# A change to a kernel

A Trainium2 kernel in raw Bass. Each change is traced through the code before it is run; then its result is given, and at the end why.

## The inputs

From the reference program:

~~~python
D_MODEL = 1024
BATCH = 1
SEQ = 1024
DEPTH = 1
N_META = 16
ATTN_WIDTH = D_MODEL // 2
SSM_WIDTH = D_MODEL - ATTN_WIDTH
N_ATTN_HEADS = 4
QK_DIM = ATTN_WIDTH // N_ATTN_HEADS // 2
V_DIM = 2 * QK_DIM
ROT_DIM = QK_DIM // 4
ROPE_THETA = 500000.0
SSM_GROUP = 16
N_SSM_GROUPS = SSM_WIDTH // SSM_GROUP
SSM_STATE = 64
D_FF = -(-8 * D_MODEL // (3 * 256)) * 256
Q_BLOCK = 128
EPS = 1e-6
QK_COLS = N_ATTN_HEADS * QK_DIM
V_COLS = N_ATTN_HEADS * V_DIM
IN_COLS = 4 * QK_COLS + V_COLS + SSM_WIDTH
_first_inputs = first_inputs
_narrow_inputs = first_inputs
D_PLE = 256
RET_HEAD_DIM = 128
RET_WIDTH = D_MODEL // 2
RET_HEADS = RET_WIDTH // RET_HEAD_DIM
RET_CHUNK = 128
RWKV_HEAD_DIM = 64
RWKV_WIDTH = D_MODEL - RET_WIDTH
RWKV_HEADS = RWKV_WIDTH // RWKV_HEAD_DIM
DECAY_LORA = 64
AAA_LORA = 64
GATE_LORA = 128
D_FF_2 = ((8 * D_MODEL + 3 * 256 - 1) // (3 * 256)) * 256
RET_COLS = 4 * RET_WIDTH
RWKV_COLS = 3 * RWKV_WIDTH + DECAY_LORA + AAA_LORA + GATE_LORA
def setup_inputs(seed=0):
    out = dict(first_inputs(seed))
    for name, value in second_inputs(seed + 1).items():
        if name != "x":
            out[name + "_2"] = value
    return out
def setup_inputs(seed=0):
    import zlib
    import numpy as np
    out = dict(_drawn_inputs(seed))
    spreads = {}
    factors = {}
    for name, (base, spread) in spreads.items():
        noise = np.random.default_rng([zlib.crc32(name.encode()), seed]).standard_normal(out[name].shape)
        drawn = base * np.exp(spread * noise) if base else spread * noise
        out[name] = __import__('jax').numpy.asarray(drawn.astype(out[name].dtype))
    for name, factor in factors.items():
        out[name] = (out[name] * factor).astype(out[name].dtype)
    return out
~~~

## The kernel

This version passes the check below. Parts that the changes do not touch are left out, as marked.

~~~python
import math
from contextlib import ExitStack
import numpy as np
import concourse.bass as bass
from concourse import mybir
F32, F32R, BF16 = mybir.dt.float32, mybir.dt.float32r, mybir.dt.bfloat16
ACT = mybir.ActivationFunctionType
ALU = mybir.AluOpType
X_AXIS = mybir.AxisListType.X
MUL, ADD, SUB = ALU.mult, ALU.add, ALU.subtract
P = 128
D = 1024
T = 1024
META = 16
L = META + T
KT = D // P
NT = T // P
BANK = 512
FF = 2816
FT = FF // P
EPS = 1e-6
HEADS, QK, VD = 4, 64, 128
ROT, THETA = QK // 4, 500000.0
LAM_INIT = 0.8 - 0.6 * math.exp(-0.3 * 0)
GROUPS, SG, SN = 32, 16, 64
OCT = 8
NOCT = L // OCT
BLOCKS, RUN = 10, NOCT // 10
PAIRS = GROUPS // 2
GB = 8
LAGS = OCT + 1
RH, RD = 4, 128
WH, WN = 8, 64
CH = 64
RW_TILES = 14
RW_ORDER = (12, 13) + tuple(range(12))
SLOTS = 6
U_SSM, U_V, U_QK, U_GLU, U_OUT = 0, 4, 8, 16, 18
# ... lines 39 to 48 left out
AT_W = AT_ACT + 2 * KT * L * 4
AT_CONST = AT_W + 2 * SLOTS * 4096
ARENA = AT_CONST + 7168
# ... lines 52 to 54 left out
    def post(self, ins, sem):
        ins.then_inc(sem, 1)
        self.given[sem.name] = self.given.get(sem.name, 0) + 1
        return self.given[sem.name]
    def give(self, ins, sem):
        self.eng.wait_ge(sem, self.post(ins, sem))
# ... lines 61 to 63 left out
def build(nc, t):
    place = lambda name, shape, dt, at: nc.alloc_sbuf_tensor_at(name, shape, dt, offset=at)
# ... lines 66 to 73 left out
    ones = place("ones", [P, P], F32, AT_CONST + 512)
# ... lines 75 to 79 left out
    eps_col = small[:, 255:256]
    ps = nc.alloc_psum_tensor("ps", [P, 8, BANK], F32)
# ... lines 82 to 86 left out
    AT_MIX = AT_KEEP + 4352
    AT_HEADS = ARENA + 33408
    AT_PROJ = AT_HEADS + 39168
    AT_OUT = AT_PROJ + 10496
    NEAR = META + BANK
# ... lines 92 to 100 left out
    w_hi_made, w_ready, unit_done = sem("w_hi_made"), sem("w_ready"), sem("unit_done")
    act_step, dve_step = sem("act_step"), sem("dve_step")
# ... lines 103 to 113 left out
    acts, ws = (act_hi, act_lo), (w_hi, w_lo)
# ... lines 115 to 123 left out
    FAR = [("u", m, s) for m in range(4) for s in (0, 2)] + [("u", m, 1) for m in range(4)] + [("v", i, 1) for i in range(HALF, NT)] + [("qk", m, 1) for m in range(8)]
    FAR_U = 12
    FAR_PIECES = sum(1 if s == 2 else 4 for _, _, s in FAR) + 1
# ... lines 127 to 136 left out
    def far_done(n):
        kind, m, _ = FAR[n]
# ... lines 139 to 143 left out
    TB, TG, TQ = 8, 4, 2
    u_in = place("u_in", [P, GROUPS, NOCT], F32, ARENA)
    xs = place("xs", [P, 2, PAIRS, NOCT + 1], F32, ARENA + 16640)
    tables_at = {}
    at = AT_HEADS
    for name, shape in (("ssm_vec", [P, 3, PAIRS]), ("wv", [P, 24, PAIRS]), ("b_t", [P, 2, PAIRS, SG]), ("c_t", [P, 2, PAIRS, SG]), ("c_n", [P, 2, PAIRS, SG]),
                        ("bb", [P, 2, PAIRS, SG]), ("pw", [P, 2, PAIRS, LAGS]), ("d_t", [P, PAIRS, SG]), ("ca", [P, 2, 2, TQ, LAGS, SG]),
                        ("cab", [P, 2, TQ * LAGS * SG]), ("g_t", [P, 2, 2, TQ, OCT, SG]), ("g_tmp", [P, 2, TQ * OCT * SG]), ("gt_out", [P, 2, TQ, 2, P]),
                        ("kd", [SG, TG, 2 * P])):
        tables_at[name] = place(f"{name}_s", shape, F32, at)
# ... lines 154 to 166 stand in the diff
    m_t = place("m_t", [P, TG, P], F32, AT_OUT + 4384)
    factors_ready = sem("factors_ready")
    ssm_landed = sem("ssm_landed")
    ca_ready, tables_stored, g_ready, g_turned, gt_ready = sem("ca_ready"), sem("tables_stored"), sem("g_ready"), sem("g_turned"), sem("gt_ready")
    kd_psum, kd_ready, ssm_s, ssm_x, ssm_scanned = (
        sem("kd_psum"), sem("kd_ready"), sem("ssm_s"), sem("ssm_x"), sem("ssm_scanned"))
    tab_landed = sem("tab_landed")
    y_psum, y_kept, y_landed = sem("y_psum"), sem("y_kept"), sem("y_landed")
    def attention_tiles(h, at):
        pairs, keys, tiles = 2 - h, META + BANK * (h + 1), HALF * (h + 1) + 1
        tiles_at = {}
        for name, shape, dt in (("q_pair", [P, pairs, 2, BANK], F32), ("k_pair", [P, pairs, 2, keys], F32), ("v_pair", [P, pairs, tiles, 2 * VD], F32),
                                ("e_br", [P, 2, 2, keys], F32), ("a_t", [P, tiles, P], F32), ("o_n", [P, 2, VD], F32), ("o_sq", [P, VD], BF16)):
# ... lines 180 to 187 left out
    o_normed, o_turned, o_hi, o_lo = sem("o_normed"), sem("o_turned"), sem("o_hi"), sem("o_lo")
    qk_landed, v_landed = sem("qk_landed"), sem("v_landed")
    HEAD_UNITS = HEADS * HALF
    ATT_STEPS = 1 + 4 * (HEAD_UNITS + 1)
# ... lines 192 to 201 left out
    def score_rows(h, u, br):
        n = (unit_of(h, u)[1] + 1) * P + META
# ... lines 204 to 215 stand in the diff
        sem("y_hi"), sem("y_lo"), sem("glu_psum"), sem("glu_sig"), sem("glu_sq"), sem("glu_sum"), sem("glu_root"),
        sem("glu_prod"), sem("glu_hi"), sem("glu_lo"))
# ... lines 218 to 333 left out
        sem(f"rw_{name}") for name in ("mm", "dve", "act", "pool", "norm", "turn", "rooted")]
# ... lines 335 to 369 left out
                [ff_unit(f, kind, m)] if part == 0 else [] for kind, m, part in FF_CHUNKS]
# ... lines 371 to 378 stand in the diff
                    + token_starts(range(U_PLE, U_PLE + 10)) + [[]] * NORM_STEPS)
    def spread(total, n):
        return [total * (k + 1) // n - total * k // n for k in range(n)]
    def fills(norm, proj, rest):
# ... lines 383 to 411 stand in the diff
                EVENTS[phase].append(("dense", len(ORDER)))
            done += n
        assert done == len(dense) and len(mix) == len(FILLS[phase])
    ORDER += [(1, u) for chunk in dense_starts for u in chunk]
    AT = {key: pos for pos, key in enumerate(ORDER)}
# ... lines 417 to 419 left out
    def _(sp):
        for pos, (_, u) in enumerate(ORDER):
            if pos >= SLOTS:
                sp.wait_ge(unit_done, pos - SLOTS + 1)
            sp.dma_start(w_raw[:, pos % SLOTS], t["weights"][u]).then_inc(w_landed[pos % SLOTS], 16)
    @block.gpsimd
    def _(pool):
        made = [0]
        def split_to(n):
            for pos in range(made[0], min(n, len(ORDER))):
                s = pos % SLOTS
                raw = w_raw[:, s]
                pool.wait_ge(w_landed[s], 16 * (pos // SLOTS + 1))
                pool.tensor_tensor(w_hi[:, s], raw, ones[:, 0:1].to_broadcast([P, 1024]), MUL).then_inc(w_hi_made, 1)
                pool.wait_ge(w_hi_made, pos + 1)
                pool.tensor_tensor(w_lo[:, s], raw, w_hi[:, s].bitcast(F32), SUB).then_inc(w_ready, 1)
                made[0] = pos + 1
        pool_given = {}
        def give(ins, sem, value=None):
            ins.then_inc(sem, 1)
            pool_given[sem.name] = pool_given.get(sem.name, 0) + 1
            assert value in (None, pool_given[sem.name])
            pool.wait_ge(sem, pool_given[sem.name])
        def mul(out, a, b, sem=pool_step, value=None, op=MUL):
            give(pool.tensor_tensor(out, a, b, op), sem, value)
# ... lines 445 to 489 left out
        def input_factors(b):
# ... lines 491 to 497 left out
            mul(second, back(1), inp(1))
            mul(g_t[:, b % 2, 0], first, second, op=SUB)
# ... lines 500 to 511 stand in the diff
            for side, started in EVENTS[phase]:
                split_to(started + 4)
# ... lines 514 to 517 left out
    def _(act):
        tally = Tally(act)
        give, post, take = tally.give, tally.post, tally.take
        loads = [0, 0, 0]
        stores = [0, 0, 0]
        def fn(out, in_, func, **kw):
            return act.activation(out, in_, func, **kw)
# ... lines 525 to 528 left out
        def load_row(c, n, into=row):
            g, rows, r0, _ = tiles_of(c)[n]
# ... lines 531 to 540 left out
        def spills_landed(*slots):
            for r in slots:
                act.wait_ge(spilled[r], 16 * spills[r])
# ... lines 544 to 601 left out
        def project_far():
            act.wait_ge(rope_done, ROPES)
            act.dma_start(rope[:, :, 0:BANK], t["rope"][:, :, NEAR:L]).then_inc(const_landed, 16)
            for n, (kind, m, s) in enumerate(FAR):
                if kind == "qk" and m >= 2:
                    store_far(m - 2)
                if s != 2:
# ... lines 609 to 614 stand in the diff
                    c0, c1 = SPANS[s]
                    o0, o1 = {0: (META // OCT, NEAR // OCT), 1: (0, BANK // OCT), 2: (0, META // OCT)}[s]
                    src = ps[:, n % 2, 0:c1 - c0].rearrange("p (c s) -> p c s", s=OCT)
                    give(fn(u_t[:, m % 2, :, o0:o1].rearrange("p s c -> p c s"), src, ACT.Copy), proj_kept)
                    if s:
                        first, last = (0, NEAR // OCT) if s == 2 else (NEAR // OCT, NOCT)
                        spill(t["u_scratch"][m][:, :, first:last], u_t[:, m % 2, :, 0:last - first], m % 2)
                elif kind == "v":
                    spills_landed(0)
                    act.wait_ge(*far_done(n))
# ... lines 625 to 634 stand in the diff
                    give(fn(qk_raw[:, m % 2, 0:BANK], ps[:, 0, :], ACT.Copy, scale=QK ** -0.5 if m < 4 else 1.0), proj_kept)
# ... lines 636 to 642 left out
        def load_ssm():
            for dst, name in ((ssm_vec[:, :, :], "ssm_vec"), (b_t[:, :, :, :], "ssm_b"), (c_t[:, :, :, :], "ssm_c"),
                              (glu_vec, "glu_vec")):
# ... lines 646 to 651 stand in the diff
            act.dma_start(ca2[:, :, :, :, :], t["ca_scratch"][b]).then_inc(tab_landed, 16)
            for s in range(OCT):
                act.dma_start(m_t[SG * s:SG * s + SG], t["kd_scratch"][:, TG * b:TG * b + TG, SG * (OCT - s):SG * (OCT - s) + P]).then_inc(tab_landed, 16)
        def ssm():
# ... lines 656 to 659 left out
            for b in range(TB):
# ... lines 661 to 671 left out
                act.dma_start(t["gt_scratch"][b], gt_out[:, b % 2]).then_inc(tables_stored, 16)
# ... lines 673 to 678 stand in the diff
                take(ssm_s)
                for ri in range(2):
                    give(fn(xs[:, ri, q, 1:NOCT + 1], ps[:, 2 + ri, 0:TQ * NOCT].rearrange("p (q c) -> p q c", q=TQ), ACT.Copy), ssm_x if ri else act_step)
# ... lines 682 to 688 stand in the diff
                spills_landed(1)
# ... lines 690 to 707 left out
        def exponent(h, u, br):
# ... lines 709 to 714 left out
            give(fn(attn[h]["e_br"][:, v % 2, br, 0:n], score_rows(h, u, br), ACT.Exp,
                    bias=small[:, col:col + 1], accum_out=small[:, col + 2:col + 3]), s_exp)
        def attention(h):
            if h == 0:
# ... lines 719 to 721 left out
                act.wait_ge(tables_stored, 16 * 3 * TB)
# ... lines 723 to 733 left out
            for u in range(HEAD_UNITS + 1):
                v, more = HEAD_UNITS * h + u, u < HEAD_UNITS
                for step in range(4):
# ... lines 737 to 754 left out
                    if h and u == 2 * HALF and step == 2:
# ... lines 756 to 761 stand in the diff
            c0 = (META + BANK * h) // OCT
            for m in range(4):
                for j in range(8):
                    act.dma_start(y_raw[SG * j:SG * j + SG, m], y_view[:, :, 8 * m + j, c0:c0 + BANK // OCT]).then_inc(y_landed, 16)
            yield
            act.wait_ge(y_landed, 16 * 32 * (h + 1))
            whole = lambda a, m: a[:, m].rearrange("p t c -> p (t c)")
            for m in range(4):
                give(fn(whole(y_raw, m), whole(y_raw, m), ACT.Gelu), act_step)
            for m in range(4):
                give(fn(yh[:, m], whole(y_raw, m), ACT.Copy), y_hi)
            yield
            for m in range(4):
                if m % 2:
# ... lines 776 to 786 stand in the diff
                act.wait_ge(glu_prod, 4 * (2 * h + 1) + m + 1)
                give(fn(act_hi[:, 4 + m, cols].rearrange("p (c t) -> p t c", t=OCT), y_raw[:, m], ACT.Copy), glu_hi)
            yield
        def mix_product(h):
            total = (acc_dense, acc_mix)[h]
            for j in range(2):
                for uu in range(4):
                    for k in range(HALF):
# ... lines 795 to 801 left out
                        if uu == 3:
                            if k < HALF - 1:
                                act.wait_ge(mix_psum, (HALF - 1) * (2 * h + j) + k + 1)
                            else:
                                act.wait_ge(unit_done, AT[h, U_OUT + 4 * j + 3] + 1)
# ... lines 807 to 1161 left out
        def last_product(h):
# ... lines 1163 to 1167 left out
            for j in range(2):
                for uu in range(5):
                    for k in range(HALF):
                        if uu == 3:
                            if k < HALF - 1:
                                act.wait_ge(gate_psum, (HALF - 1) * (2 * h + j) + k + 1)
                            else:
                                act.wait_ge(unit_done, AT[h, U_PLE + 5 * j + 3] + 1)
# ... lines 1176 to 1179 left out
        def dense_half(h):
            yield from out_product(h)
            yield from dense_norm(3, h)
            yield from feed_forward(1, h)
            yield from dense_norm(4, h)
# ... lines 1185 to 1191 stand in the diff
            yield from mix_product(h)
            yield from mix_norm(h)
# ... lines 1194 to 1197 left out
        act.wait_ge(ssm_landed, 16 * 6)
# ... lines 1199 to 1201 left out
        projection, states = project(), ssm()
        for side in PROJ_EVENTS:
# ... lines 1204 to 1214 stand in the diff
                next(mix if side == "mix" else dense)
            for gen in (mix, dense):
                for _ in gen:
                    pass
        for _ in dense_half(1):
# ... lines 1220 to 1223 left out
    def _(pe):
        tally = Tally(pe)
        post, take = tally.post, tally.take
# ... lines 1227 to 1254 left out
        def project_far():
            pe.wait_ge(proj_kept, len(PROJ))
            pe.wait_ge(rope_done, ROPES)
            for n, (kind, m, s) in enumerate(FAR):
                free = len(PROJ) + n - (kind != "qk")
                if n:
                    pe.wait_ge(proj_kept, free)
                for part in range(1 if s == 2 else 4):
                    if kind == "u":
                        far_inputs(n, m, s, part)
                    elif kind == "v":
                        far_values(n, m, part)
                    else:
                        dense_products(AT[1, U_QK + m], ps[:, 0, :], part, half_cols(1), 3)
                        if m and part == 1:
                            rotate_far(m - 1)
                    yield
            rotate_far(7)
            yield
# ... lines 1274 to 1308 left out
        def value_product(n, i):
            if i == 0:
                pe.wait_ge(w_ready, AT[0, U_V + 3] + 1)
            rows, c0 = (META, 0) if i == NT else (P, META + P * i)
            for k in range(KT):
# ... lines 1314 to 1317 left out
                if i == NT and k % 2:
                    mm.then_inc(unit_done, 1)
# ... lines 1320 to 1327 left out
        def ssm():
            yield
            for b in range(TB):
# ... lines 1331 to 1345 left out
                for n in range(TQ):
                    for ri in range(2):
                        mm = pe.transpose(ps[:, 6 + b % 2, P * (2 * n + ri):P * (2 * n + ri) + P], g_t[:, b % 2, ri, n].rearrange("p s h -> p (s h)"), ident[:, :])
# ... lines 1349 to 1356 stand in the diff
                for ri in range(2):
                    for n in range(TQ):
# ... lines 1359 to 1362 left out
                yield
# ... lines 1364 to 1370 stand in the diff
                    pe.wait_ge(y_kept, 2 * b)
# ... lines 1372 to 1395 left out
        def turn_weights(h, u, b):
# ... lines 1397 to 1405 left out
            else:
                if v:
                    pe.wait_ge(o_lo, v)
# ... lines 1409 to 1420 left out
        def attention(h):
            yield
            if h == 0:
                pe.wait_ge(kd_ready, TB)
                pe.wait_ge(gt_ready, TB)
            pe.wait_ge(qk_landed, 16 * 4 * (2 if h == 0 else 3))
            for u in range(HEAD_UNITS + 1):
                v, more = HEAD_UNITS * h + u, u < HEAD_UNITS
                for step in range(4):
                    if more and not late(h, u) and step < 2 - narrow(h, u):
                        scores(h, u, step)
                        if narrow(h, u):
                            scores(h, u, 1)
                    if u and step == 0:
                        turn_weights(h, u - 1, 0)
                    if u and step == 1:
                        for b in range(1, len(key_batches(unit_of(h, u - 1)[1])) + 1):
                            turn_weights(h, u - 1, b)
                    if u and step == 2:
                        if u == 1:
                            pe.wait_ge(v_landed, 16 * 2 * (2 if h == 0 else 3))
                        if h and u == 2 * HALF + 1:
                            pe.wait_ge(v_landed, 16 * 2 * 4)
                        weigh_values(h, u - 1)
                    if u and step == 3:
                        pe.wait_ge(o_normed, v)
                        post(pe.transpose(ps[:, 7, VD:2 * VD], attn[h]["o_n"][:, (v - 1) % 2], ident[:, :]), o_turned)
                    if late(h, u) and step >= 2:
                        if h and u == 2 * HALF and step == 2:
                            pe.wait_ge(qk_landed, 16 * 4 * 4)
                        if step == 2:
                            pe.wait_ge(at_ready, TURNS[v])
# ... lines 1453 to 1474 stand in the diff
        def mix_product(h):
            if h:
                pe.wait_ge(down_added, 2 * HALF * (FT // 2))
            else:
                pe.wait_ge(y_kept, 2 * TB)
                pe.wait_ge(proj_kept, len(PROJ) + len(FAR))
                pe.wait_ge(rope_done, ROPES + 8)
            for j in range(2):
                for uu in range(4):
                    if j == 0:
                        pe.wait_ge(*((o_lo, HEAD_UNITS * (h + 1)) if uu < 2 else (glu_lo, 4 * (h + 1))))
# ... lines 1486 to 1491 stand in the diff
            pe.wait_ge(mix_kept, 2 * HALF * (h + 1))
            yield from turn_rows(1, h)
        def turn_rows(c, h):
            gx, gt_ = rows_before(c, h), turns_before(c, h)
            for step in range(NORM_STEPS):
# ... lines 1497 to 1503 left out
                    post(mm, dense_turned)
# ... lines 1505 to 1511 stand in the diff
            yield from mix_product(h)
            yield from mix_norm(h)
            yield from feed_forward(0, h)
        def dense_products(pos, out, part, x, last):
            s = pos % SLOTS
            if part == 0:
                pe.wait_ge(w_ready, pos + 1)
# ... lines 1519 to 1521 left out
            if part == last:
                mm.then_inc(unit_done, 1)
# ... lines 1524 to 1535 left out
        def down(f, h, q, n):
            e = 2 * f + h
            k, j, done = n // 2, n % 2, 2 * HALF * (FT // 2 * e + q) + n
            if n == 0:
                pe.wait_ge(w_ready, AT[h, ff_unit(f, "down", 2 * q + 1)] + 1)
                pe.wait_ge(ff_lo, FT * e + 2 * q + 2)
            if done >= 2:
                pe.wait_ge(down_added, done - 1)
# ... lines 1544 to 1896 left out
        projection, states = project(), ssm()
        for side in PROJ_EVENTS:
# ... lines 1899 to 1909 stand in the diff
                next(mix if side == "mix" else dense)
# ... lines 1911 to 1913 left out
        for _ in dense_half(1):
            pass
    @block.vector
    def _(dve):
        tally = Tally(dve)
        give, post, take = tally.give, tally.post, tally.take
        def tt(out, a, b, op, signal=dve_step):
            give(dve.tensor_tensor(out, a, b, op), signal)
        def ts(out, a, s0, op0, s1=None, op1=None, signal=dve_step):
            give(dve.tensor_scalar(out, a, s0, s1, op0) if op1 is None else dve.tensor_scalar(out, a, s0, s1, op0, op1), signal)
        def stt(out, a, s, b, op0, op1, signal=dve_step):
            give(dve.scalar_tensor_tensor(out=out, in0=a, scalar=s, in1=b, op0=op0, op1=op1), signal)
        def inverse(out, a, signal=dve_step):
            give(dve.reciprocal(out, a), signal)
        def first_norm():
            tiles = tiles_of(0)
            dve.wait_ge(gain_landed, 16)
            for step in range(len(tiles) + 2):
                if 1 <= step <= len(tiles):
                    g, rows, _, _ = tiles[step - 1]
# ... lines 1934 to 1966 left out
        def project_far():
            for kind, m, s in FAR:
                if s != 2:
                    yield
                    yield
                if kind == "qk" and m:
                    rope_far(m - 1)
                if s != 2:
                    yield
                yield
            rope_far(7)
            yield
# ... lines 1979 to 2021 left out
        def attention(h):
            yield
            for u in range(HEAD_UNITS + 1):
                v, more = HEAD_UNITS * h + u, u < HEAD_UNITS
                for step in range(4):
                    if step == 0 and u and late(h, u - 1):
                        difference(h, u - 1)
                    if more and not late(h, u) and step < 2 - narrow(h, u):
                        row_maximum(h, u, step)
                        if narrow(h, u):
                            row_maximum(h, u, 1)
                    if step == 0 and u >= 2:
                        output_low(h, u - 2)
                    if u and step == 0:
                        keep_turned(h, u - 1, 0)
                    if u and step == 1:
                        for b in range(1, len(key_batches(unit_of(h, u - 1)[1])) + 1):
                            keep_turned(h, u - 1, b)
                    if more and step == 2 and not late(h, u):
                        difference(h, u)
                    if u and step == 3:
                        take(o_root)
                        r = small[:, 160 + (v - 1) % 2:161 + (v - 1) % 2]
                        stt(attn[h]["o_n"][:, (v - 1) % 2], ps[:, 7, 0:VD], r, sub_gain[:, :], MUL, MUL, o_normed)
                    if late(h, u) and step >= 2:
                        row_maximum(h, u, step - 2)
                    if u == HEAD_UNITS and step == 3:
                        output_low(h, u - 1)
                    yield
# ... lines 2051 to 2064 left out
        def discretise():
# ... lines 2066 to 2108 left out
            for n in (1, 2, 4):
                tmp = cab[:, :, 0:PAIRS * n].rearrange("p a (q h) -> p a q h", h=n)
# ... lines 2111 to 2116 left out
        def both_ways(table, power, signal):
            for ri in range(2):
                give(dve.tensor_copy(table[:, 0, ri], power[:, 0]), dve_step)
            ts(table[:, 1, 0], power[:, 1], -1.0, MUL)
            give(dve.tensor_copy(table[:, 1, 1], power[:, 1]), signal)
        def build_factors(b):
# ... lines 2123 to 2128 left out
            one, two = [cab[:, n].rearrange("p (q l h) -> p q l h", q=TQ, l=LAGS) for n in range(2)]
# ... lines 2130 to 2134 left out
            tt(ca[:, b % 2, 1], one, two, ADD, ca_ready)
        def run_powers():
# ... lines 2137 to 2178 stand in the diff
            build_factors(1)
            yield
# ... lines 2181 to 2184 left out
            for b in range(TB):
                yield
# ... lines 2187 to 2205 stand in the diff
                take(y_hi)
                tt(yl[:, m], whole(y_raw, m), yh[:, m].bitcast(F32), SUB, y_lo)
            yield
            for m in range(4):
# ... lines 2210 to 2215 stand in the diff
            for m in range(4):
                y = whole(y_raw, m)
                stt(y, y, glu_vec[:, 4 + m:5 + m], rinv[:, :], MUL, MUL, glu_prod)
            cols = slice(META + BANK * h, META + BANK * h + BANK)
            for m in range(4):
                take(glu_hi)
                turned = lambda a: a[:, 4 + m, cols].rearrange("p (c t) -> p t c", t=OCT)
                tt(turned(act_lo), y_raw[:, m], turned(act_hi).bitcast(F32), SUB, glu_lo)
            yield
# ... lines 2225 to 2244 left out
        def low_dense(h, k):
            take(dense_hi)
            for b in range(2):
                where = (slice(None), slice(4 * b, 4 * b + 4), tok_cols(HALF * h + k))
# ... lines 2249 to 2255 stand in the diff
            for n in range(8 * HALF):
                yield
            yield from mix_norm(h)
            yield from feed_forward(0, h)
        def residual_half(h):
# ... lines 2261 to 2263 left out
            for step in range(NORM_STEPS):
# ... lines 2265 to 2275 left out
                if step >= 2:
                    g, _, _, c0 = tiles[step - 2]
# ... lines 2278 to 2582 left out
        def last_product(h):
            take(p_hi_made)
            tt(p_parts[1][:, :, :], p_raw[:, :, :], p_parts[0][:, :, :].bitcast(F32), SUB, p_ready)
            for j in range(2):
                for uu in range(5):
                    for k in range(HALF):
                        if uu == 4:
# ... lines 2590 to 2592 left out
                            else:
                                dve.wait_ge(unit_done, AT[h, U_PLE + 5 * j + 4] + 1)
# ... lines 2595 to 2609 left out
        projection, states = project(), ssm()
        for side in PROJ_EVENTS:
# ... lines 2612 to 2622 stand in the diff
                next(mix if side == "mix" else dense)
# ... lines 2624 to 2626 left out
        for _ in dense_half(1):
            pass
    ctx.close()
def declare(nc, arrays):
    t = {k: nc.dram_tensor(k, a.shape, mybir.dt.from_np(a.dtype), kind="ExternalInput").ap() for k, a in arrays.items()}
    scratch = {"res": (T, D), "u_scratch": (4, P, OCT, NOCT), "qk_scratch": (8, P, L), "v_scratch": (NT + 1, P, HEADS * VD), "ca_scratch": (8, P, 2, 2, LAGS, SG), "gt_scratch": (8, P, 2, 2, P), "kd_scratch": (SG, GROUPS, 2 * P), "y_scratch": (P, GROUPS, NOCT),
               "rw": (24, P, T), "g_scratch": (NT, P, RH * RD)}
    for k, shape in scratch.items():
# ... lines 2635 to 2665 left out
    pos = np.arange(T, dtype=f)
# ... lines 2667 to 2763 left out
~~~

## The check

Each version is built for the chip and then run in the instruction-level simulator with its race detector on. The run must end, and the outputs must be finite and agree with the reference within bounds. A version can fail by a data race, a semaphore race, a deadlock, NaN or inf, wrong values, a read of memory that it has not written, or a refusal by the build. The simulator fills memory that was never written with NaN and refuses most reads of bytes that still belong to an earlier tile.

## Change 1, to the kernel above

~~~diff
--- before.py
+++ after.py
@@ -154,13 +154,12 @@
         at += 4 * math.prod(shape[1:])
     assert at <= AT_PROJ
     ssm_vec, wv, b_t, c_t, c_n, bb, pw, d_t, ca, cab, g_t, g_tmp, gt_out, kd = tables_at.values()
-    wx = place("wx", [P, 4, PAIRS], F32, AT_CONST + 6400)
     a_step = place("a_step", [P, 2, 2, PAIRS], F32, AT_CONST + 6144)
-    SCAN_PARTS = 11
+    SCAN_PARTS = 13
+    VECTOR_PAIRS = 10
     a_run = place("a_run", [P, 2, 2, PAIRS], F32, AT_OUT)
     px = place("px", [P, 2, PAIRS, RUN], F32, AT_OUT + 256)
-    local = place("local", [P, 2, 2, PAIRS, BLOCKS], F32, AT_OUT + 1920)
-    spread_tmp = place("spread_tmp", [P, 2, 4, BLOCKS - 1, RUN - 1], F32, AT_OUT + 1920)
+    scan_tmp = [place("scan_tmp_vector", [P, 2, 324], F32, AT_OUT + 1920), place("scan_tmp_pool", [P, 2, 216], F32, AT_OUT + 4512)]
     gt = place("gt", [P, 2, TQ, 2, P], F32, AT_OUT)
     yb = place("yb", [P, TG, NOCT], F32, AT_OUT)
     ca2 = place("ca2", [P, 2, TQ, LAGS, SG], F32, AT_OUT + 2080)
@@ -204,12 +203,15 @@
         first = 4 + br if narrow(h, u) else 4
         banks = (n + BANK - 1) // BANK
         return ps[:, first:first + banks, :].rearrange("p b n -> p (b n)")[:, 0:n]
-    y_raw = place("y_raw", [P, 4, OCT, BANK // OCT], F32, AT_MIX)
-    yh = place("yh", [P, 4, BANK], F32R, AT_MIX + 8192)
-    yl = place("yl", [P, 4, BANK], F32R, AT_MIX + 16384)
-    ysq = place("ysq", [P, 4, BANK], F32, AT_MIX + 24576)
-    sig = place("sig", [P, 4, BANK], F32, AT_MIX + 32768)
-    rinv = place("rinv", [P, BANK], F32, AT_MIX + 40960)
+    def glu_tiles(h):
+        at = (ARENA, AT_MIX)[h]
+        tiles_at = [place(f"y_raw_{h}", [P, 4, OCT, BANK // OCT], F32, at)]
+        for n, (name, dt) in enumerate((("yh", F32R), ("yl", F32R), ("ysq", F32), ("sig", F32))):
+            tiles_at.append(place(f"{name}_{h}", [P, 4, BANK], dt, at + 8192 * (n + 1 if h or n < 2 else 2 * n - 3)))
+        tiles_at.append(place(f"rinv_{h}", [P, BANK], F32, at + (40960 if h else 16384)))
+        return tiles_at
+    glu_at = [glu_tiles(0), glu_tiles(1)]
+    glu_bank = lambda h, m: 4 + m if h else 2 + m % 2
     glu_vec = small[:, 192:200]
     GLU_STEPS = 4
     y_hi, y_lo, glu_psum, glu_sig, glu_sq, glu_sum, glu_root, glu_prod, glu_hi, glu_lo = (
@@ -371,8 +373,7 @@
     def token_starts(us):
         return [[u] if i == 0 else [] for u in us for i in range(HALF)]
     NORM_STEPS, RET_STEPS, RW_STEPS = HALF + 2, 4 * HALF + 1, 14 * NT + 4
-    glu_starts = lambda h: [[], [(h, U_GLU), (h, U_GLU + 1)]] + [[]] * (GLU_STEPS - 2)
-    heads_starts = glu_starts(0) + [[]] * ATT_STEPS + glu_starts(1)
+    heads_starts = [[]] * (ATT_STEPS + 1) + [[U_GLU, U_GLU + 1]] + [[]] * (GLU_STEPS - 2)
     mix_starts = [[]] * NORM_STEPS + [[U_RW + m] for m in RW_ORDER] + [[u] for u in range(U_RET, U_RET + 16)] + [[]] * (RET_STEPS + RW_STEPS)
     first_starts = token_starts(range(U_OUT, U_OUT + 8)) + [[]] * NORM_STEPS + ff_starts(0)
     dense_starts = (token_starts(range(U_WO, U_WO + 8)) + [[]] * NORM_STEPS + ff_starts(1) + [[]] * NORM_STEPS
@@ -383,29 +384,30 @@
         ahead = norm + proj + [0] * 16 + [2] * RET_STEPS + [8, 5]
         return ahead + spread(rest - sum(ahead), RW_STEPS - 2)
     def fills_heads(ahead, through, rest):
-        return [ahead, 0, 0, 0] + [ahead] + spread(through - 2 * ahead, ATT_STEPS - 1) + [8, 4, 4, rest - through - 16]
+        return [ahead] + spread(through - ahead, ATT_STEPS - 1) + [8, 4, 4, rest - through - 16]
     FILLS = {1: fills_heads(8, 8 * HALF + NORM_STEPS + 224, len(first_starts)),
              2: fills([10, 8, 6, 6, 4, 4], [0] * RW_TILES, len(first_starts)),
              3: fills([5, 3, 3, 3, 8, 10], [1] * NORM_STEPS + [0] * (RW_TILES - NORM_STEPS), len(dense_starts))}
     PROJ_EVENTS = ["proj", "ssm"] + ["proj"] * 5 + ["ssm", "proj"] * TB + ["proj"] * 5
     assert PROJ_EVENTS.count("proj") == len(PROJ) + 2
     def head_events():
-        events, done = ["heads"] + ["far"] * 8, 8
-        extra = [[]] * 18 + [["ssm"]] * (TB + SCAN_PARTS + 2) + ([[]] * 3 + [["ssm"]]) * (TB - 1)
-        early = 14
+        events, done, early = ["heads"] + ["far"] * 8, 8, 14
+        states, scan, outputs = 13, 21, 38
+        at = [states + b for b in range(TB)] + [scan + n for n in range(SCAN_PARTS)] + [outputs - 1] + [outputs + 3 * b for b in range(TB)]
+        gated = (60, 63, 65, 67)
         for n in range(ATT_STEPS - 1):
             now = 8 + 2 * (n + 1) if n < early else min(FAR_PIECES, 8 + 2 * early + (FAR_PIECES - 8 - 2 * early) * (n + 1 - early) // (ATT_STEPS - 5 - early))
-            events += ["heads"] + ["far"] * (now - done) + (extra[n] if n < len(extra) else [])
+            events += ["heads"] + ["far"] * (now - done) + ["ssm"] * at.count(n) + ["glu"] * gated.count(n)
             done = now
-        assert done == FAR_PIECES and len(extra) <= ATT_STEPS - 1
+        assert done == FAR_PIECES and events.count("ssm") == TB + SCAN_PARTS + 1 + TB
         return events
     HEAD_EVENTS = head_events()
-    ORDER = [(0, u) for u in range(U_V, U_GLU)] + [(0, u) for u in range(U_V)] + [(1, u) for u in range(U_V, U_GLU)]
+    ORDER = [(0, u) for u in range(U_V, U_GLU)] + [(0, u) for u in range(U_V)] + [(1, u) for u in range(U_V, U_GLU)] + [(0, U_GLU), (0, U_GLU + 1)]
     EVENTS, PHASE_START = {}, {}
     for phase, h, mix, dense in ((1, 1, heads_starts, first_starts), (2, 0, mix_starts, first_starts), (3, 1, mix_starts, dense_starts)):
         EVENTS[phase], PHASE_START[phase], done = [], len(ORDER), 0
         for step, n in zip(mix, FILLS[phase]):
-            ORDER += [u if isinstance(u, tuple) else (h, u) for u in step]
+            ORDER += [(h, u) for u in step]
             EVENTS[phase].append(("mix", len(ORDER)))
             for chunk in dense[done:done + n]:
                 ORDER += [(1 - h, u) for u in chunk]
@@ -500,12 +502,57 @@
             mul(first, back(0), inp(1))
             mul(second, back(1), inp(0))
             mul(g_t[:, b % 2, 1], first, second, g_ready, b + 1, ADD)
+        own = slice(VECTOR_PAIRS, PAIRS)
+        owned = PAIRS - VECTOR_PAIRS
+        own_tmp = lambda n: [scan_tmp[1][:, a, 0:n] for a in range(2)]
+        def scan_within(steps):
+            x = xs[:, :, own, 1:NOCT + 1].rearrange("p r q (i j) -> p r q i j", j=RUN)
+            now, other = [a.rearrange("p (r q i) -> p r q i", r=2, q=owned) for a in own_tmp(2 * owned * BLOCKS)]
+            factor = lambda a: a_step[:, a, :, own].unsqueeze(3).to_broadcast([P, 2, owned, BLOCKS])
+            for j in steps:
+                mul(now, x[:, :, :, :, j - 1], factor(0))
+                mul(other, x[:, ::-1, :, :, j - 1], factor(1))
+                mul(now, now, other, op=ADD)
+                mul(x[:, :, :, :, j], x[:, :, :, :, j], now, op=ADD)
+        def scan_ends():
+            now, other = [a.rearrange("p (r q) -> p r q", r=2) for a in own_tmp(2 * owned)]
+            for i in range(1, BLOCKS):
+                before, end = RUN * i, RUN * i + RUN
+                mul(now, xs[:, :, own, before], a_run[:, 0, :, own])
+                mul(other, xs[:, ::-1, own, before], a_run[:, 1, :, own])
+                mul(now, now, other, op=ADD)
+                mul(xs[:, :, own, end], xs[:, :, own, end], now, op=ADD)
+        def scan_spread(q, last):
+            x = xs[:, :, q:q + 2, 1:NOCT + 1].rearrange("p r q (i j) -> p r q i j", j=RUN)
+            shape = [P, 2, BLOCKS - 1, RUN - 1]
+            end = lambda ri: x[:, ri, :, 0:BLOCKS - 1, RUN - 1].unsqueeze(3).to_broadcast(shape)
+            power = lambda ri: px[:, ri, q:q + 2, 0:RUN - 1].unsqueeze(2).to_broadcast(shape)
+            one, two = [a.rearrange("p (q i j) -> p q i j", q=2, i=BLOCKS - 1) for a in own_tmp(math.prod(shape[1:]))]
+            for ri in range(2):
+                out = x[:, ri, :, 1:BLOCKS, 0:RUN - 1]
+                mul(one, end(ri), power(0))
+                mul(two, end(1 - ri), power(1))
+                mul(one, one, two, op=ADD if ri else SUB)
+                if last and ri:
+                    pool.tensor_tensor(out, out, one, ADD).then_inc(ssm_scanned, 1)
+                else:
+                    mul(out, out, one, op=ADD)
         pool.wait_ge(const_landed, 16 * 5)
         split_to(6)
         pool.wait_ge(factors_ready, 1)
         for b in range(TB):
             input_factors(b)
             split_to(8 + b)
+        split_to(20)
+        pool.wait_ge(ssm_x, TB)
+        pool.wait_ge(factors_ready, 2)
+        for part in range(3):
+            scan_within(range(1 + 4 * part, 5 + 4 * part))
+            split_to(21 + part)
+        scan_ends()
+        for n in range(owned // 2):
+            scan_spread(VECTOR_PAIRS + 2 * n, n == owned // 2 - 1)
+            split_to(25 + n)
         split_to(PHASE_START[2] + 4)
         for phase, h in ((2, 0), (3, 1)):
             mix = mixing(h)
@@ -609,6 +656,8 @@
                     for part in range(3):
                         yield
                 if kind == "u":
+                    if s == 1 and m:
+                        load_inputs(m - 1)
                     if s != 2:
                         spills_landed(m % 2)
                     act.wait_ge(*far_done(n))
@@ -625,10 +674,7 @@
                     give(fn(v_o[:, :], ps[:, n % 2, :], ACT.Copy), proj_kept)
                     spill(t["v_scratch"][m], v_o[:, :], 0)
                     if n == FAR_U:
-                        spills_landed(0, 1)
-                        for e in range(OCT):
-                            act.dma_start(u_in[SG * e:SG * e + SG], t["u_scratch"][:, :, e, :].rearrange("m (g h) c -> h (m g) c", h=SG)).then_inc(ssm_landed, 16)
-                        load_input_factors(0)
+                        load_inputs(3)
                 else:
                     act.wait_ge(qk_stored[m % 2], 16 * (4 + m // 2))
                     act.wait_ge(*far_done(n))
@@ -646,6 +692,11 @@
                 act.dma_start(dst, t[name]).then_inc(ssm_landed, 16)
             for par in range(2):
                 act.dma_start(d_t[SN * par:SN * par + SG], t["ssm_d"][:, par:GROUPS:2]).then_inc(ssm_landed, 16)
+        def load_inputs(m):
+            spills_landed(m % 2)
+            act.wait_ge(ssm_landed, 16 * (6 + OCT * m))
+            for e in range(OCT):
+                act.dma_start(u_in[SG * e:SG * e + SG, 8 * m:8 * m + 8], t["u_scratch"][m, :, e, :].rearrange("(g h) c -> h g c", h=SG)).then_inc(ssm_landed, 16)
         def load_input_factors(b):
             act.dma_start(gt[:, b % 2], t["gt_scratch"][b]).then_inc(tab_landed, 16)
         def load_tables(b):
@@ -673,6 +724,9 @@
                 yield
             for b in range(TB):
                 q = slice(TQ * b, TQ * b + TQ)
+                if b == 0:
+                    spills_landed(0, 1)
+                    load_input_factors(0)
                 if b + 1 < TB:
                     act.wait_ge(tab_landed, 16 * (b + 1))
                     load_input_factors(b + 1)
@@ -682,7 +736,7 @@
                 yield
             for part in range(SCAN_PARTS):
                 yield
-            act.wait_ge(ssm_scanned, 1)
+            act.wait_ge(ssm_scanned, 2)
             load_tables(0)
             yield
             for b in range(TB):
@@ -756,6 +810,7 @@
                         load_values(1, 1)
                     yield
         def glu(h):
+            y_raw, yh, yl, ysq, sig, rinv = glu_at[h]
             if h == 0:
                 spills_landed(0, 1)
             y_view = t["y_scratch"].rearrange("(t h) g c -> h t g c", h=SG)
@@ -776,11 +831,11 @@
                     act.wait_ge(unit_done, AT[h, U_GLU + m // 2] + 1)
                 else:
                     take(glu_psum)
-                give(fn(sig[:, m], ps[:, 4 + m, :], ACT.Sigmoid, bias=glu_vec[:, m:m + 1]), glu_sig)
+                give(fn(sig[:, m], ps[:, glu_bank(h, m), :], ACT.Sigmoid, bias=glu_vec[:, m:m + 1]), glu_sig)
             act.preload_act_table_set("natural_log_exp_and_others")
             yield
             take(glu_sum)
-            give(fn(rinv[:, :], ps[:, 4, :], ACT.Ln, bias=eps_col, scale=1.0 / (4 * P)), act_step)
+            give(fn(rinv[:, :], ps[:, glu_bank(h, 0), :], ACT.Ln, bias=eps_col, scale=1.0 / (4 * P)), act_step)
             give(fn(rinv[:, :], rinv[:, :], ACT.Exp, scale=-0.5), glu_root)
             cols = slice(META + BANK * h, META + BANK * h + BANK)
             for m in range(4):
@@ -1185,7 +1240,6 @@
             yield from last_product(h)
             yield from dense_norm(5, h)
         def heads_half(h):
-            yield from glu(0)
             yield from attention(h)
             yield from glu(h)
         def first_dense(h):
@@ -1204,11 +1258,12 @@
             next(projection if side == "proj" else states)
         for _ in projection:
             pass
-        heads = attention(0)
-        far = project_far()
+        heads, far, gated = attention(0), project_far(), glu(0)
         for side in HEAD_EVENTS:
-            next({"heads": heads, "ssm": states, "far": far}[side])
+            next({"heads": heads, "ssm": states, "far": far, "glu": gated}[side])
         for _ in far:
+            pass
+        for _ in gated:
             pass
         for phase, mix, dense in ((1, heads_half(1), first_dense(0)), (2, mixing(0), first_dense(1)), (3, mixing(1), dense_half(0))):
             for side, _ in EVENTS[phase]:
@@ -1349,8 +1404,7 @@
                 post(mm, g_turned)
                 yield
             for b in range(TB):
-                if b == 0:
-                    pe.wait_ge(ssm_landed, 16 * (6 + OCT))
+                pe.wait_ge(ssm_landed, 16 * (6 + OCT * (b // 2 + 1)))
                 pe.wait_ge(tab_landed, 16 * (b + 1))
                 if b:
                     pe.wait_ge(ssm_x, b)
@@ -1364,7 +1418,7 @@
             for part in range(SCAN_PARTS):
                 yield
             yield
-            pe.wait_ge(ssm_scanned, 1)
+            pe.wait_ge(ssm_scanned, 2)
             for b in range(TB):
                 pe.wait_ge(tab_landed, 16 * (TB + 9 * (b + 1)))
                 if b:
@@ -1453,22 +1507,27 @@
                         scores(h, u, step - 2)
                     yield
         def glu(h):
+            y_raw, yh, yl, ysq, sig, rinv = glu_at[h]
             yield
             pe.wait_ge(y_lo, 4 * (h + 1))
-            pe.wait_ge(o_lo, HEAD_UNITS * (h + 1))
+            pe.wait_ge(*((o_lo, HEAD_UNITS * 2) if h else (y_kept, 2 * TB)))
             for m in range(4):
                 pos = AT[h, U_GLU + m // 2]
                 pe.wait_ge(w_ready, pos + 1)
+                if h == 0 and m >= 2:
+                    pe.wait_ge(glu_sig, m - 1)
                 for k in range(4):
                     w0 = BANK * (m % 2) + P * k
                     for w, a in PASSES:
-                        mm = pe.matmul(ps[:, 4 + m, :], ws[w][:, pos % SLOTS, w0:w0 + P], (yh, yl)[a][:, k, :],
+                        mm = pe.matmul(ps[:, glu_bank(h, m), :], ws[w][:, pos % SLOTS, w0:w0 + P], (yh, yl)[a][:, k, :],
                                        start=(k, w, a) == (0, 0, 0), stop=(k, w, a) == (3, 1, 0))
                 post(mm, unit_done if m % 2 else glu_psum)
             yield
             for m in range(4):
+                if h == 0 and m == 0:
+                    pe.wait_ge(glu_sig, 3)
                 pe.wait_ge(glu_sq, 4 * h + m + 1)
-                mm = pe.matmul(ps[:, 4, :], ones[:, :], ysq[:, m, :], start=m == 0, stop=m == 3)
+                mm = pe.matmul(ps[:, glu_bank(h, 0), :], ones[:, :], ysq[:, m, :], start=m == 0, stop=m == 3)
             post(mm, glu_sum)
             yield
             yield
@@ -1486,6 +1545,8 @@
                     for k in range(HALF):
                         if j and uu == 0:
                             pe.wait_ge(mix_kept, 2 * HALF * h + k + 1)
+                        if (h, j, uu, k) == (0, 0, 0, 2):
+                            pe.wait_ge(glu_root, 1)
                         token_product(AT[h, U_OUT + 4 * j + uu], k, uu, acts, tok_cols(HALF * h + k), (0, 3, 0), mix_psum)
                         yield
         def mix_norm(h):
@@ -1505,7 +1566,6 @@
                 yield
             pe.wait_ge(dense_ready, gt_ + HALF)
         def heads_half(h):
-            yield from glu(0)
             yield from attention(h)
             yield from glu(h)
         def first_dense(h):
@@ -1899,11 +1959,12 @@
             next(projection if side == "proj" else states)
         for _ in projection:
             pass
-        heads = attention(0)
-        far = project_far()
+        heads, far, gated = attention(0), project_far(), glu(0)
         for side in HEAD_EVENTS:
-            next({"heads": heads, "ssm": states, "far": far}[side])
+            next({"heads": heads, "ssm": states, "far": far, "glu": gated}[side])
         for _ in far:
+            pass
+        for _ in gated:
             pass
         for phase, mix, dense in ((1, heads_half(1), first_dense(0)), (2, mixing(0), first_dense(1)), (3, mixing(1), dense_half(0))):
             for side, _ in EVENTS[phase]:
@@ -2137,42 +2198,46 @@
             give(dve.tensor_copy(px[:, 0, :, 0], a_step[:, 0, 0]), dve_step)
             give(dve.tensor_copy(px[:, 1, :, 0], a_step[:, 1, 1]), dve_step)
             wide = lambda v, n: v.unsqueeze(2).to_broadcast([P, PAIRS, n])
-            scratch = local[:, :].rearrange("p a r q i -> p a (r q i)")
             for have, n in ((1, 1), (2, 2), (4, 4), (8, RUN - 8)):
-                tmp = scratch[:, :, 0:PAIRS * n].rearrange("p a (q h) -> p a q h", h=n)
+                tmp = scan_tmp[0][:, :, 0:PAIRS * n].rearrange("p a (q h) -> p a q h", h=n)
                 cmul(px[:, 0, :, have:have + n], px[:, 1, :, have:have + n], wide(px[:, 0, :, have - 1], n), wide(px[:, 1, :, have - 1], n),
                      px[:, 0, :, 0:n], px[:, 1, :, 0:n], tmp[:, 0], tmp[:, 1])
-            both_ways(a_run, px[:, :, :, RUN - 1], dve_step)
+            both_ways(a_run, px[:, :, :, RUN - 1], factors_ready)
         def scan_within(steps):
-            x = xs[:, :, :, 1:NOCT + 1].rearrange("p r q (i j) -> p r q i j", j=RUN)
-            now, other = local[:, 0], local[:, 1]
-            factor = lambda n: a_step[:, n].unsqueeze(3).to_broadcast([P, 2, PAIRS, BLOCKS])
+            n = VECTOR_PAIRS
+            x = xs[:, :, 0:n, 1:NOCT + 1].rearrange("p r q (i j) -> p r q i j", j=RUN)
+            now, other = [scan_tmp[0][:, a, 0:2 * n * BLOCKS].rearrange("p (r q i) -> p r q i", r=2, q=n) for a in range(2)]
+            factor = lambda a: a_step[:, a, :, 0:n].unsqueeze(3).to_broadcast([P, 2, n, BLOCKS])
             for j in steps:
                 tt(now, x[:, :, :, :, j - 1], factor(0), MUL)
                 tt(other, x[:, ::-1, :, :, j - 1], factor(1), MUL)
                 tt(now, now, other, ADD)
                 tt(x[:, :, :, :, j], x[:, :, :, :, j], now, ADD)
         def scan_ends(blocks):
-            now, other = wx[:, 0:2, :], wx[:, 2:4, :]
+            n = VECTOR_PAIRS
+            now, other = [scan_tmp[0][:, a, 0:2 * n].rearrange("p (r q) -> p r q", r=2) for a in range(2)]
             for i in blocks:
                 before, end = RUN * i, RUN * i + RUN
-                tt(now, xs[:, :, :, before], a_run[:, 0], MUL)
-                tt(other, xs[:, ::-1, :, before], a_run[:, 1], MUL)
+                tt(now, xs[:, :, 0:n, before], a_run[:, 0, :, 0:n], MUL)
+                tt(other, xs[:, ::-1, 0:n, before], a_run[:, 1, :, 0:n], MUL)
                 tt(now, now, other, ADD)
-                tt(xs[:, :, :, end], xs[:, :, :, end], now, ADD)
-        def scan_spread(part, signal):
-            q = slice(4 * part, 4 * part + 4)
+                tt(xs[:, :, 0:n, end], xs[:, :, 0:n, end], now, ADD)
+        def scan_spread(q0, q1, last):
+            q, shape = slice(q0, q1), [P, q1 - q0, BLOCKS - 1, RUN - 1]
             x = xs[:, :, q, 1:NOCT + 1].rearrange("p r q (i j) -> p r q i j", j=RUN)
-            shape = [P, 4, BLOCKS - 1, RUN - 1]
             end = lambda ri: x[:, ri, :, 0:BLOCKS - 1, RUN - 1].unsqueeze(3).to_broadcast(shape)
             power = lambda ri: px[:, ri, q, 0:RUN - 1].unsqueeze(2).to_broadcast(shape)
-            one, two = spread_tmp[:, 0], spread_tmp[:, 1]
+            size = math.prod(shape[1:])
+            one, two = [scan_tmp[0][:, a, 0:size].rearrange("p (q i j) -> p q i j", q=q1 - q0, i=BLOCKS - 1) for a in range(2)]
             for ri in range(2):
                 out = x[:, ri, :, 1:BLOCKS, 0:RUN - 1]
                 tt(one, end(ri), power(0), MUL)
                 tt(two, end(1 - ri), power(1), MUL)
                 tt(one, one, two, ADD if ri else SUB)
-                tt(out, out, one, ADD, signal if ri else dve_step)
+                if last and ri:
+                    post(dve.tensor_tensor(out, out, one, ADD), ssm_scanned)
+                else:
+                    tt(out, out, one, ADD)
         def ssm():
             discretise()
             build_factors(0)
@@ -2187,19 +2252,20 @@
             dve.wait_ge(ssm_x, TB)
             run_powers()
             yield
-            for part in range(4):
-                scan_within(range(1 + 3 * part, 4 + 3 * part))
+            for part in range(6):
+                scan_within(range(1 + 2 * part, 3 + 2 * part))
                 yield
             for blocks in (range(1, 6), range(6, BLOCKS)):
                 scan_ends(blocks)
                 yield
-            for part in range(4):
-                scan_spread(part, ssm_scanned if part == 3 else dve_step)
+            for q0, q1 in ((0, 3), (3, 6), (6, 8), (8, VECTOR_PAIRS)):
+                scan_spread(q0, q1, q1 == VECTOR_PAIRS)
                 yield
             yield
             for b in range(TB):
                 yield
         def glu(h):
+            y_raw, yh, yl, ysq, sig, rinv = glu_at[h]
             yield
             whole = lambda a, m: a[:, m].rearrange("p t c -> p (t c)")
             for m in range(4):
@@ -2210,6 +2276,8 @@
                 take(glu_sig)
                 y = whole(y_raw, m)
                 tt(y, y, sig[:, m], MUL, glu_prod)
+                if h == 0:
+                    dve.wait_ge(unit_done, AT[0, U_GLU + 1] + 1)
                 tt(ysq[:, m], y, y, MUL, glu_sq)
             yield
             take(glu_root)
@@ -2249,7 +2317,6 @@
                 tt(act_lo[where], ps[:, 2 * (k % 2) + b, :].rearrange("p (k n) -> p k n", k=4), act_hi[where].bitcast(F32), SUB,
                    dense_ready if b else dve_step)
         def heads_half(h):
-            yield from glu(0)
             yield from attention(h)
             yield from glu(h)
         def first_dense(h):
@@ -2612,11 +2679,12 @@
             next(projection if side == "proj" else states)
         for _ in projection:
             pass
-        heads = attention(0)
-        far = project_far()
+        heads, far, gated = attention(0), project_far(), glu(0)
         for side in HEAD_EVENTS:
-            next({"heads": heads, "ssm": states, "far": far}[side])
+            next({"heads": heads, "ssm": states, "far": far, "glu": gated}[side])
         for _ in far:
+            pass
+        for _ in gated:
             pass
         for phase, mix, dense in ((1, heads_half(1), first_dense(0)), (2, mixing(0), first_dense(1)), (3, mixing(1), dense_half(0))):
             for side, _ in EVENTS[phase]:
~~~

### Trace

1. Hunks in order.
- Tiles: `wx`, `local`, `spread_tmp` go; `scan_tmp_vector` at AT_OUT+1920, `scan_tmp_pool` at AT_OUT+4512; `SCAN_PARTS` 13.
- `glu_tiles(h)`: h=0 at ARENA, h=1 at AT_MIX; `glu_bank`: 2 and 3 for h=0.
- `heads_starts`, `fills_heads`, `head_events`, `ORDER`: glu(0) moves into the head events at 60, 63, 65, 67.
- gpsimd: scan of pairs 10..15, with `split_to` calls between.
- scalar: `load_inputs(m)` per m; `load_input_factors(0)` moved; `ssm_scanned` wait becomes 2; glu tiles and banks.
- tensor: `ssm_landed` threshold per b; `ssm_scanned` 2; glu waits; `glu_root` wait in `mix_product`.
- vector: scan of pairs 0..9, `factors_ready` second post, `unit_done` wait in glu.

2. Scan space. NOCT=130, RUN=13. Vector scratch is 2*324*4=2592, ending at 4512. Pool scratch is 2*216*4=1728, ending at 6240, below the 6432 where `m_t` ends. Vector uses: powers 16*5=80, within 2*10*10=200, spread 3*9*12=324. Pool: 2*6*10=120 and 2*9*12=216. All fit, and each operand has at most three free dims.

3. Does the pool read unwritten bytes? It reads `xs` after `pool.wait_ge(ssm_x, TB)`, and `px`, `a_run`, `a_step` after `factors_ready` 2. The second post is the last copy of `both_ways(a_run, ..., factors_ready)`, behind the waited px writes. The pool operands are all SBUF. The Trainium skill's GPSIMD page warns that consecutive Pool instructions are no barrier between cores; `mul` waits after each one, and only the last op lacks a self wait, with nothing reading it on that queue.

4. Do the two scans share bytes? Pairs 0..9 and 10..15 are disjoint in `xs`, scratches are disjoint, and px and a_run are only read. `ssm_scanned` gets one increment from each, and both waiters ask for 2, so neither alone can release them. `m_t`, `ca2` and `yb` come behind that wait.

5. Can the pool starve the tensor engine? ORDER positions: 0..11, SSM inputs 12..15, far values 16..19, far qk 20..27, glu 28 and 29. `split_to(20)` needs unit_done 14, an input unit finished by head step 13. The pool then waits for state b=7 (step 20). Far pieces at step n: 36+49*(n-13)//50; qk starts at piece 53, n=31, so nothing past position 19 is needed before the states. `split_to(23)` needs unit_done 17, from the last far value entry (piece 52, n=30). `split_to(25)` and `(26)` before the signal need 19 and 20, also met there. `split_to(27)` needs 21 but follows the signal. The waits on `ssm_scanned` sit at 37 (scalar) and 38 (tensor). No cycle.

6. Piece counts. ssm events: 8+13+1+8=30. Scalar 8, 13, 1, 8; tensor the same; vector scan 1+6+2+4=13. `FILLS[1]` has 1+68+4=73 entries, and heads_starts 70+1+2=73. The fill sum is `rest`.

7. Input loads. `load_inputs(m-1)` runs at the s=1 entry of m, with `spills_landed((m-1)%2)` covering both spans of m-1. Destination [16, 8, 130] matches "(g h) c -> h g c". State b uses groups 4b..4b+3, so m=b//2, and the wait is 16*(6+8*(b//2+1)). Each batch is issued only after the earlier total has landed, so an intermediate count cannot be filled by a later batch. `load_inputs(3)` is at piece 40, n=18; b=6 is at n=19. In time.

8. `load_input_factors(0)`, now at b=0, n=13, after all far inputs. Stores into gt_scratch are covered by `act.wait_ge(tables_stored, 16 * 3 * TB)` at the start of attention(0). tensor waits tab_landed 16. Good.

9. glu(0) tiles: y_raw 0..8192, yh 8192, yl 16384, ysq on yh, sig 24576..32768, rinv on yl; the end is below 33408, so attention tiles from AT_HEADS are untouched. u_in and xs are last used by output b=7 at event 59; the y_raw loads follow at 60 behind `spills_landed(0, 1)`. ysq over yh: vector waits unit_done 30, which is after all sixteen k-steps. rinv over yl: behind `take(glu_sum)`.

10. Banks 2 and 3. m=0 waits `y_kept` 16; m=2 and m=3 wait glu_sig 1 and 2; the sum into bank 2 waits glu_sig 3. Sigmoid 4 reads bank 3, away from the sum. `mix_product` waits glu_root before k=2, which covers both banks if k names the bank; `token_product` is left out.

11. Does the new glu_sig wait inside tensor piece 2 (event 63) close a cycle? Scalar reaches piece 3 only after its head steps 64 and 65, while tensor's steps 64 and 65 come after the blocked piece. At u=16 there are no scores left; tensor's work there is `turn_weights`, kept by the vector `keep_turned`. The vector's low part at step 0 is for u-2, whose turn was posted at event 63 before the glu piece. The value product is at 66, after scalar's piece 3. Far finishes at n=63 too, before it. The scalar lines for those two steps are left out, but no printed line has scalar consuming a tensor result of 64 or 65. Vector piece 3 waits glu_sig, from scalar's piece 3, and unit_done 30, from piece 2. Tensor piece 3 then gets glu_sq. No cycle shows.

12. Next phase. The y_raw in ARENA is read last by vector for act_lo, posting glu_lo. Accumulator writes on scalar follow mix_psum, whose product waits `glu_lo` 4 from uu=2 on. Any earlier DMA into ARENA, and where attention(1) sits, is in left-out lines. Sizes suggest it is beyond the dense area. glu(0) writes act columns 16..528 only after far products, which for those columns ended at n=13.

13. Other uses of the removed `wx` or `local` are not visible in printed lines. Weighing all: no printed line gives a failure. The riskiest new access is ysq over yh, closed by `dve.wait_ge(unit_done, AT[0, U_GLU + 1] + 1)`; the riskiest wait is glu_sig inside tensor's second piece, closed by the u=16 step contents. The forecast is a pass, with residual doubt about a hang or a race in left-out lines.

Verdict before the run: it passes the check (chance of passing: 75 in 100).

### Result

The version passed the check. It also gave the right result on a Trainium2 chip.

## Why change 1 passed

A near version failed with a data race:

~~~text
PsumBankConflict: PSUM bank conflict (core 0): PE WRITE(ps) and the earlier Activation READ(ps) both use PSUM bank 2, partitions 0-31, and nothing orders them: the earlier instruction is Activation instruction #498 and engine PE is only synchronized with Activation instructions through #497.
Prior Instruction I-4468 : ACT Activation wait:S[glu_sum]>=1 out=[dt.float32@rinv_0_114_set:[[512, 128], [1, 512]]] in=[dt.float32@ps_set+1024:[[4096, 128], [1, 512]], dt.float32@small_58_set+255:[[256, 128], [1, 1]], 0.001953125, 0] func=ActivationFunctionType.Ln  update:S[act_step]++1
[cut]
~~~

From that version to this one:

~~~diff
--- before.py
+++ after.py
@@ -1546,4 +1546,6 @@
                         if j and uu == 0:
                             pe.wait_ge(mix_kept, 2 * HALF * h + k + 1)
+                        if (h, j, uu, k) == (0, 0, 0, 2):
+                            pe.wait_ge(glu_root, 1)
                         token_product(AT[h, U_OUT + 4 * j + uu], k, uu, acts, tok_cols(HALF * h + k), (0, 3, 0), mix_psum)
                         yield
~~~

The easiest break is the move of half 0's gate into banks 2 and 3: `glu_bank = lambda h, m: 4 + m if h else 2 + m % 2`. Scalar's last read of bank 2 is the `Ln` on `ps[:, glu_bank(h, 0), :]`, at element offset 1024. The next tensor writer there is likely the `token_product` of (j, uu, k) = (0, 0, 2), whose body is left out. Its first waits are `y_kept`, `proj_kept`, `rope_done` and, for uu < 2, `o_lo`. None follows the `Ln`; `glu_lo` is asked only from uu = 2.

The near version lacks exactly `pe.wait_ge(glu_root, 1)`. Its message names a PE write and the `Ln` read of PSUM bank 2, with PE synchronized only through Activation #497, one instruction before the `Ln`, #498. `glu_root` is raised by the `Exp`, issued after `give` has waited for the `Ln` to complete, so the wait orders the write. Bank 3's last reader, the fourth sigmoid, is earlier still and also waited for.

In the kernel before the change the gate used banks 4 to 7 (`ps[:, 4 + m, :]`), away from that writer.

The PSUM page of the Trainium skill gives the rule: two engines touching one bank and quadrant must be ordered, since the hardware does not arbitrate.

The trace in hindsight. The forecast was right. Step 10 decided it, finding `glu_root` before k=2, though conditionally on the left-out `token_product`; the near message confirms bank 2. Step 12 is false in "which for those columns ended at n=13": near columns are s=0, whose last piece is 19, reached at n=5; n=13 ends the far-column pieces of the inputs (36), and the far value and qk pieces follow. Step 13 named ysq over yh as the riskiest access, while the near version failed on bank 2. Step 5's finishing times for units, step 11's contents of scalar steps 64 and 65, and step 12's first accumulator write rested on left-out lines; the pass settles those doubts for the simulator, and the chip run gave the right result.

To carry over. When a phase is moved to other PSUM banks, find for each new bank the last reader on the other engine and the next tensor write after it, and check that a wait on a semaphore raised after that read stands before that write.
